# A change to a kernel

A Trainium2 kernel in Tile for eight cores. Each change is traced through the code before it is run; then its result is given, and at the end why.

## The inputs

From the reference program:

~~~python
D_MODEL = 1024
BATCH = 1
SEQ = 512
DEPTH = 2
HGRN_HEADS = 4
HGRN_DK = D_MODEL // (2 * HGRN_HEADS)
HGRN_DV = D_MODEL // (2 * HGRN_HEADS)
RET_HEADS = 4
RET_DK = D_MODEL // (2 * RET_HEADS)
RET_DV = D_MODEL // (2 * RET_HEADS)
LIN_CHUNK = 64
EVEN_COLS = [HGRN_HEADS * HGRN_DK, HGRN_HEADS * HGRN_DK, HGRN_HEADS * HGRN_DV, HGRN_HEADS * HGRN_DV,
             RET_HEADS * RET_DK, RET_HEADS * RET_DK, RET_HEADS * RET_DV, RET_HEADS * RET_DV]
EVEN_MIX_OUT = HGRN_HEADS * HGRN_DV + RET_HEADS * RET_DV
NSA_HD = 64
NSA_HEADS = D_MODEL // NSA_HD
NSA_KV_GROUPS = 2
CMP_BLOCK = 32
CMP_STRIDE = 16
SLC_BLOCK = 64
SLC_TOPN = 16
WINDOW = 512
Q_BLOCK = 128
KVW = NSA_KV_GROUPS * NSA_HD
ODD_COLS = [NSA_HEADS * NSA_HD, KVW, KVW, KVW, KVW, KVW, KVW, 3 * NSA_HEADS]
FFN_HIDDEN = ((8 * D_MODEL // 3 + 255) // 256) * 256
N_EVEN = (DEPTH + 1) // 2
N_ODD = DEPTH // 2
RMS_EPS = 1e-6
NEG_INF = -1e30
FORCE_SCORE = 1e9
kernel_name = "hgrn2_retention_nsa_hybrid"
def setup_float32(seed: int = 0) -> dict:
    key = jax.random.key(0)
    ks = jax.random.split(key, 20)
    f32 = jnp.float32
    w = lambda k, shape, fan_in: jax.random.normal(k, shape, f32) * (fan_in ** -0.5)
    gain = lambda k, shape: 1.0 + 0.02 * jax.random.normal(k, shape, f32)
    even_in = sum(EVEN_COLS)
    odd_in = sum(ODD_COLS)
    return {
        'x': jax.random.normal(ks[0], (BATCH, SEQ, D_MODEL), f32),
        'mix_norm': gain(ks[1], (DEPTH, D_MODEL)),
        'ffn_norm': gain(ks[2], (DEPTH, D_MODEL)),
        'final_norm': gain(ks[3], (D_MODEL,)),
        'even_w_in': w(ks[4], (N_EVEN, D_MODEL, even_in), D_MODEL),
        'hgrn_lower_bounds': 0.1 * jax.random.normal(ks[5], (N_EVEN + 1, HGRN_HEADS * HGRN_DK), f32),
        'hgrn_out_norm': gain(ks[6], (N_EVEN, HGRN_DV)),
        'ret_out_norm': gain(ks[7], (N_EVEN, RET_DV)),
        'even_w_out': w(ks[8], (N_EVEN, EVEN_MIX_OUT, D_MODEL), EVEN_MIX_OUT),
        'odd_w_in': w(ks[9], (N_ODD, D_MODEL, odd_in), D_MODEL),
        'cmp_pos_k': 0.1 * jax.random.normal(ks[10], (N_ODD, CMP_BLOCK, NSA_HD), f32),
        'cmp_pos_v': 0.1 * jax.random.normal(ks[11], (N_ODD, CMP_BLOCK, NSA_HD), f32),
        'cmp_w1_k': w(ks[12], (N_ODD, CMP_BLOCK * NSA_HD, NSA_HD), CMP_BLOCK * NSA_HD),
        'cmp_w2_k': w(ks[13], (N_ODD, NSA_HD, NSA_HD), NSA_HD),
        'cmp_w1_v': w(ks[14], (N_ODD, CMP_BLOCK * NSA_HD, NSA_HD), CMP_BLOCK * NSA_HD),
        'cmp_w2_v': w(ks[15], (N_ODD, NSA_HD, NSA_HD), NSA_HD),
        'odd_w_out': w(ks[16], (N_ODD, NSA_HEADS * NSA_HD, D_MODEL), NSA_HEADS * NSA_HD),
        'ffn_w_gate_up': w(ks[17], (DEPTH, D_MODEL, 2 * FFN_HIDDEN), D_MODEL),
        'ffn_w_down': w(ks[18], (DEPTH, FFN_HIDDEN, D_MODEL), FFN_HIDDEN),
    }
def setup_float32(seed=0):
    import zlib
    import numpy as np
    out = dict(_drawn_inputs(seed))
    spreads = {}
    factors = {'ffn_norm': 2.953,
     'final_norm': 9.016,
     'hgrn_lower_bounds': 8.0,
     'hgrn_out_norm': 6.027,
     'ret_out_norm': 6.029,
     'cmp_pos_k': 64.0,
     'cmp_pos_v': 8.0,
     'cmp_w1_k': 7.149,
     'cmp_w2_k': 7.677}
    for name, (base, spread) in spreads.items():
        noise = np.random.default_rng([zlib.crc32(name.encode()), seed]).standard_normal(out[name].shape)
        drawn = base * np.exp(spread * noise) if base else spread * noise
        out[name] = __import__('jax').numpy.asarray(drawn.astype(out[name].dtype))
    for name, factor in factors.items():
        out[name] = (out[name] * factor).astype(out[name].dtype)
    return out
def setup_inputs():
    return {k: jnp.asarray(v).astype(jnp.bfloat16) for k, v in setup_float32(0).items()}
~~~

## The kernel

This version passes the check below. Parts that the changes do not touch are left out, as marked.

~~~python
import numpy as np
import ml_dtypes
from concourse import bass, mybir
BF = mybir.dt.bfloat16
F32 = mybir.dt.float32
U8 = mybir.dt.uint8
ACT = mybir.ActivationFunctionType
ALU = mybir.AluOpType
AX = mybir.AxisListType
G = [list(range(8))]
NEG = -1e30
EPS = 1e-6
def input_shard_spec():
    return {
        "even_w_in": (None, None, "core_a"),
        "ffn_w_down": (None, ("core_a", "core_b", "hbm"), None),
    }
def bf16(a):
    return np.asarray(a, dtype=np.float32).astype(ml_dtypes.bfloat16)
def const_arrays():
    idx = np.arange(128)
    c = {}
# ... lines 23 to 83 left out
def kernel(tc, ins, outs):
    nc = tc.nc
    V, S, P, T, Y = nc.vector, nc.scalar, nc.gpsimd, nc.tensor, nc.sync
# ... lines 87 to 90 left out
    ) as rp, tc.psum_pool(name="ps", bufs=4) as pp:
        def sb(shape, dt, name, tag=None):
            return ap.tile(shape, dt, name=name, tag=tag or name)
        def wt(shape, dt, name):
            return wp.tile(shape, dt, name=name, tag=name)
        def tmp(shape, dt, tag, bufs=2):
            return rp.tile(shape, dt, name=tag, tag=tag, bufs=bufs)
        def ps(shape, dt=F32, tag="a"):
            return pp.tile(shape, dt, name="ps_" + tag, tag=tag)
        def dep(x, y):
            tc.add_manual_dep(
                x.ins, y.ins.name,
                mybir.DependencyInfo(mybir.DependencyClass.NoSync, mybir.DependencyReason.DATA), reason="order",
            )
        LE = "natural_log_exp_and_others"
        x_t = [sb([128, 1024], BF, "x_t%d" % i, "yr%d" % i if i < 3 else "res") for i in range(4)]
        xv = ins["x"][0].rearrange("(i p) d -> p i d", p=128)
        ident = wt([128, 128], BF, "ident")
# ... lines 109 to 123 left out
        def load_win(e, j):
            e.dma_start(
                out=win[:, j],
                in_=ins["even_w_in"][0, :, bass.ds(head * 128 + j * 512, 128)].rearrange("(k p) c -> p k c", p=128),
            )
# ... lines 129 to 148 left out
        def hold(src, *dsts):
            for d in dsts:
                V.tensor_copy(d, src[0:1, 0:1])
        def hold_ffn(src, gu, dn):
            hold(src, gu[0:1, 0, 0, 0:1], gu[0:1, 1, 0, 0:1], dn[0:1, 0, 0:1], dn[0:1, 2, 0:1])
        def load_ffn(l, after=None):
            gu = wt([128, 2, 8, 352], BF, f"gu{l}")
            dn = wt([128, 3, 1024], BF, f"dn{l}")
            if after is not None:
                hold_ffn(after, gu, dn)
            for j in range(2):
                Y.dma_start(
                    out=gu[:, j],
                    in_=ins["ffn_w_gate_up"][l, :, bass.ds(pid * 352 + j * 2816, 352)].rearrange(
                        "(k p) c -> p k c", p=128
                    ),
                )
            Y.dma_start(out=dn[:, 0:2], in_=ins["ffn_w_down"][l, 0:256, :].rearrange("(k p) c -> p k c", p=128))
            Y.dma_start(out=dn[0:96, 2], in_=ins["ffn_w_down"][l, 256:352, :])
            return gu, dn
        gu0, dn0 = load_ffn(0)
        wq = wt([128, 8, 128], BF, "wq")
        wcc = wt([128, 8, 128], BF, "wcc")
# ... lines 172 to 175 left out
        w2 = wt([128, 64], BF, "w2")
        pos = wt([32, 128], BF, "pos")
        caus = wt([128, 2, 128], BF, "caus")
        cmc = wt([128, 4, 31], BF, "cmc")
# ... lines 180 to 190 left out
        V.memset(epsc[:], EPS)
        def warm(n, rhs=None):
            rhs = wrm[:] if rhs is None else rhs
            p = ps([128, rhs.shape[-1]], F32, "b")
            for _ in range(n):
                T.matmul(p[:], ones[:, 0:128], rhs, start=True, stop=True)
# ... lines 197 to 199 left out
        V.memset(ATd[:], 0.0)
        ATo = sb([128, 2, 256], BF, "ATo")
        ATs = sb([128, 2, 128], BF, "ATs")
        m32 = sb([128, 4, 32], BF, "m32")
# ... lines 204 to 208 left out
        gix = [0, 18, 8, 26, 34]
        xnTh = [sb([128, 2, 512], BF, "xnT%d" % z, "hn%d" % z) for z in range(4)]
        xr = lambda k: xnTh[k // 2][:, k % 2]
        kq = sb([128, 2, 512], BF, "kq")
# ... lines 213 to 217 left out
        on = sb([128, 2], F32, "on")
        RP = 1024 * EPS
# ... lines 220 to 222 left out
        V.memset(epsx[:], RP)
        def sumsq(e, i, c0, c1, o):
            junk = tmp([128, 1024], BF, "junk")
            if e is S:
                S.activation(junk[:, c0:c1], x_t[i][:, c0:c1], ACT.Square, accum_out=ssx[:, o : o + 1])
            else:
                e.scalar_tensor_tensor(
                    junk[:, c0:c1], x_t[i][:, c0:c1], 1.0, x_t[i][:, c0:c1], ALU.mult, ALU.mult,
                    accum_out=ssx[:, o : o + 1],
                )
        def rstd_x(i):
            r, q = rsx[:, i : i + 1], ssx[:, i : i + 1]
            if i in (0, 2):
                if i:
                    P.tensor_scalar(r, q, ssx[:, 4:5], RP, ALU.add, ALU.add)
                else:
                    P.tensor_scalar(r, q, RP, None, ALU.add)
                P.tensor_tensor(r, r, mhalf[:, 0:1], ALU.pow)
            else:
                S.activation(r, q, ACT.Ln, bias=epsx[:])
                S.activation(r, r, ACT.Exp, scale=-0.5)
        def scale_x(i):
            V.tensor_scalar(xs[i][:], x_t[i][:], rsx[:, i : i + 1], 32.0, ALU.mult, ALU.mult)
        def xpose(z, k):
            zs = slice(z * 256, z * 256 + 256)
            pt = ps([128, 256], BF, "b" if k % 3 else "a")
            for i in range(2):
                T.transpose(pt[:, i * 128 : (i + 1) * 128], xs[2 * z + i][:, k * 128 : (k + 1) * 128], ident[:])
            if k > (5 if z else 2):
                S.activation(xr(k)[:, zs], pt[:], ACT.Copy, scale=gmf[:, k : k + 1])
            else:
                V.tensor_scalar(xr(k)[:, zs], pt[:], gmf[:, k : k + 1], None, ALU.mult)
        def clamp(o, p):
            V.tensor_scalar(o, p, -44.0, None, ALU.max)
        def sigm3(o, step, scale=1.0):
            if step == 1:
                S.activation(o, o, ACT.Ln, bias=1.0, scale=scale)
            else:
                S.activation(o, o, ACT.Exp, scale=-1.0)
        def projT(w, j0, j1, tag, rhs, kt=8):
            p = ps([j1 - j0, 512], F32, tag)
            for k in range(kt):
                T.matmul(p[:], w(k)[:, j0:j1], rhs(k), start=(k == 0), stop=(k == kt - 1))
            return p
        hz = [slice(0, 256), slice(256, 512)]
        sq = sb([128, 512], F32, "sq")
        sg = sb([128, 512], F32, "sg")
        sgn = sb([128, 512], F32, "sgn")
        hlT = sb([128, 4, 128], BF, "hlT")
        vt = sb([128, 4, 128], BF, "vt")
        qc = sb([128, 512], F32, "qc", "gqc")
        E = mybir.EngineType
        with tc.manual_schedule(engines={E.PE, E.DVE, E.Activation, E.Pool}):
            warm(10)
            sumsq(V, 0, 0, 1024, 0)
            sumsq(S, 1, 0, 1024, 1)
# ... lines 279 to 284 left out
            pgm = ps([128, 18], BF, "b")
            T.transpose(pgm[:], gmrA[:], ident[0:18, 0:18])
            V.tensor_copy(gmf[:, 0:18], pgm[:])
            sumsq(S, 3, 0, 1024, 3)
# ... lines 289 to 301 left out
            for t in range(3):
                sigm3(lbf[:, 0:1], t)
            for k in range(8):
                xpose(1, k)
                if k == 5:
                    V.tensor_scalar(lbf[:, 1:2], lbf[:, 0:1], -1.0, 1.0, ALU.mult, ALU.add)
                    V.tensor_tensor(e1[:, 3:4], lbf[:, 1:2], flags[:, 0:1], ALU.mult)
                    V.tensor_scalar(e1[:, 2:3], e1[:, 3:4], -1.0, None, ALU.mult)
                    V.scalar_tensor_tensor(e1[:, 4:5], lbf[:, 0:1], flags[:, 0:1], flags[:, 3:4], ALU.mult, ALU.add)
            def l_xpose(z):
                zs = slice(2 * z, 2 * z + 2)
                plt = ps([128, 2, 128], BF, "a")
                for i in range(2):
                    T.transpose(plt[:, i], Lf[:, (2 * z + i) * 128 : (2 * z + i + 1) * 128], ident[:])
                V.tensor_copy(hlT[:, zs], plt[:])
            def half_proj(z, p, j):
                for k in range(8):
                    T.matmul(p[:], win[:, j, k], xr(k)[:, hz[z]], start=(k == 0), stop=(k == 7))
            def v_proj(i):
                for k in range(8):
                    T.matmul(pv[:, i], xr(k)[:, i * 128 : (i + 1) * 128], win[:, 2, k], start=(k == 0), stop=(k == 7))
            def g_proj(k0, k1):
                for k in range(k0, k1):
                    T.matmul(pg[:], win[:, 3, k], xr(k), start=(k == 0), stop=(k == 7))
            pd, ex, xl, pa = {}, {}, {}, {}
            def lev_pe(n):
                pd[n] = ps([128, 4, 128], F32, "a")
                for i in range(4):
                    rhs = []
                    if n < 7:
                        rhs = [(i, n)]
                    elif n == 7:
                        rhs = [(i, 8 if i % 2 == 0 else 7)]
                    else:
                        rhs = [[(0, 8), (1, 9)], [(1, 8)], [(2, 7)], [(3, 7), (2, 9)]][i]
                    for z, (a, b) in enumerate(rhs):
                        T.matmul(pd[n][:, i], hlT[:, a], lev[:, b], start=(z == 0), stop=(z == len(rhs) - 1))
            def lev_exp(n):
                ex[n] = tmp([128, 512], BF, "ex", bufs=4)
                S.activation(ex[n][:], pd[n][:].rearrange("p i t -> p (i t)"), ACT.Exp)
            def lev_mul(n):
                xl[n] = tmp([128, 512], BF, "xl", bufs=4)
                for h in range(2):
                    sl = lambda t: t.rearrange("p (b h m) -> p b h m", h=2, m=1 << n)[:, :, h]
                    (V if h or n in VK else P).tensor_tensor(sl(xl[n][:]), sl(ex[n][:]), sl(kq[:, h]), ALU.mult)
# ... lines 347 to 381 left out
            def mm_ev(n):
                p = pa[n]
                if n == 8:
                    S.copy(ATo[:], p[:])
                elif n == 7:
                    V.tensor_copy(ATs[:], p[:])
# ... lines 388 to 394 left out
            VK = (6, 7, 4)
            kt1 = [tmp([128, 256], F32, "f1k") for z in range(2)]
            pq = [ps([128, 256], F32, "b") for z in range(2)]
            for j, p, dst in ((1, pf, sf), (0, pq, qc)):
# ... lines 399 to 401 left out
            pgm = ps([128, 26], BF, "b")
            T.transpose(pgm[:], gmrB[:], ident[0:26, 0:26])
            V.tensor_copy(gmf[:, 18:44], pgm[:])
            V.tensor_scalar(on[:, 0:1], gmf[:, 42:43], flags[:, 0:1], None, ALU.mult)
            V.scalar_tensor_tensor(on[:, 1:2], gmf[:, 43:44], flags[:, 1:2], on[:, 0:1], ALU.mult, ALU.add)
            pv = ps([128, 4, 128], F32, "b")
            h0, h1_ = hz
            gs = flags[:, 0:1]
            def lf(z):
                S.activation(Lf[:, hz[z]], sf[:, hz[z]], ACT.Ln, scale=e1[:, 3:4], bias=e1[:, 4:5])
                P.tensor_scalar(kt1[z][:], sf[:, hz[z]], e1[:, 2:3], e1[:, 3:4], ALU.mult, ALU.add)
            def sq_step(z, t):
                if t == 0:
                    S.activation(sq[:, hz[z]], qc[:, hz[z]], ACT.Exp, scale=-1.0)
                else:
                    sigm3(sq[:, hz[z]], t, gs)
            def kq0(z):
                V.scalar_tensor_tensor(kq[:, 0, hz[z]], pf[z][:], flags[:, 2:3], kt1[z][:], ALU.mult, ALU.add)
            def kq1(z):
                V.tensor_tensor(kq[:, 1, hz[z]], qc[:, hz[z]], sq[:, hz[z]], ALU.mult)
            sigm3(sf[:, h0], 0)
            sigm3(sf[:, h0], 1)
            sigm3(sf[:, h1_], 0)
            sigm3(sf[:, h0], 2)
            sigm3(sf[:, h1_], 1)
            lf(0)
            sigm3(sf[:, h1_], 2)
            sq_step(0, 0)
            lf(1)
# ... lines 431 to 446 left out
            LV = [8, 7, 5, 4, 3, 2, 1, 0, 6]
# ... lines 448 to 452 left out
            for n in LV[:3]:
                lev_exp(n)
            S.copy(vt[:], pv[:])
            lev_exp(4)
            lev_mul(8)
            mm_ev("d")
            def sg_step(t):
                if t == 0:
                    S.activation(sg[:], gc[:], ACT.Exp, scale=-1.0)
                else:
                    sigm3(sg[:], t)
            gk = 2
            for t in range(1, 10):
# ... lines 466 to 476 left out
                if t == 5:
                    po = [ps([128, 256], F32, "a") for z in range(2)]
                    T.matmul(po[0][:, 128:256], vt[:, 0], ATs[:, 0], start=True, stop=False)
                    T.matmul(po[1][:], vt[:, 0], ATo[:, 0], start=True, stop=False)
                    T.matmul(po[1][:], vt[:, 1], ATo[:, 1], start=False, stop=False)
                    T.matmul(po[1][:, 128:256], vt[:, 2], ATs[:, 1], start=False, stop=False)
                if t == 5:
# ... lines 484 to 487 left out
                if t in (6, 7):
                    warm(1, wrm[:, 0:256])
                if t == 8:
                    for g in range(4):
                        (V.tensor_copy if g % 2 else S.copy)(
                            ATd[32 * g : 32 * g + 32, :, 32 * g : 32 * g + 32], m32[32 * g : 32 * g + 32]
                        )
            for z in range(2):
                ktop = (P if z else V).tensor_tensor(sgn[:, hz[z]], gc[:, hz[z]], sg[:, hz[z]], ALU.mult)
            osend = sb([128, 8, 64], BF, "osend")
            osf = osend[:].rearrange("p s t -> p (s t)")
            osq = tmp([128, 512], BF, "b1k", bufs=4)
            ou = tmp([128, 512], F32, "f2k", bufs=4)
            rs = tmp([128, 512], F32, "f2k", bufs=4)
            pss = []
            for z in range(2):
# ... lines 504 to 506 left out
                S.activation(osq[:, zs], po[z][:], ACT.Square)
                V.scalar_tensor_tensor(ou[:, zs], po[z][:], on[:, 1:2], sgn[:, zs], ALU.mult, ALU.mult)
            for z in range(2):
                zs = hz[z]
# ... lines 511 to 513 left out
            for z in range(2):
                zs = hz[z]
                S.activation(rs[:, zs], rs[:, zs], ACT.Exp, scale=-0.5)
                V.tensor_tensor(osf[:, zs], ou[:, zs], rs[:, zs], ALU.mult)
        def finish(pieces, gi, name, table, defer=True):
            q = tmp([128, 8, 64], BF, "b1k", bufs=4)
            hs = [sb([128, 2, 64], BF if defer else F32, name + "_hs%d" % z, ("hs%d" if defer else "hsf%d") % z) for z in range(4)]
            pss = ps([128, 64], F32, "b")
            pj = []
            for j in range(4):
                p = pieces(j)
                pj.append(p)
                g0 = gix[gi] + 2 * j
                hl = V.tensor_tensor(
                    hs[j][:], p[:], gmf[:, g0 : g0 + 2].unsqueeze(2).to_broadcast([128, 2, 64]), ALU.mult
                )
                a = S.activation(q[:, 2 * j : 2 * j + 2], p[:], ACT.Square)
            if gi == 4:
                return q, hs
            for k in range(8):
                T.matmul(pss[:], ones[:], q[:, k], start=(k == 0), stop=(k == 7))
            warm(NW[gi], q[:].rearrange("p k t -> p (k t)"))
            r = tmp([128, 64], F32, "nr")
            a = S.activation(r[:], pss[:], ACT.Ln, bias=epsc[:], scale=1.0 / 1024)
            if table is not None:
                dep(a, table)
            last = S.activation(r[:], r[:], ACT.Exp, scale=-0.5)
            if not defer:
                hf = hs
                hs = [sb([128, 2, 64], BF, name + "_hb%d" % z, "hs%d" % z) for z in range(4)]
                for z in range(4):
                    V.tensor_tensor(hs[z][:], hf[z][:], r[:].unsqueeze(1).to_broadcast([128, 2, 64]), ALU.mult)
                r = None
            hn, rr = gather(hs, r, name)
            res = sb([128, 2, 8, 64], BF, name + "_res", "res")
            for j in range(4):
                js = slice(2 * j, 2 * j + 2)
                dep(V.tensor_copy(res[:, 0, js], pj[j][:]), hl)
                V.tensor_tensor(res[:, 1, js], pj[j][:], res[:, 0, js], ALU.subtract)
            return res, hn, rr, last
        NW = {1: 0, 2: 0, 3: 0}
        def gather(hs, r, name):
            hn = [sb([128, 2, 512], BF, name + "_%d" % z, "hn%d" % z) for z in range(4)]
            rr = None if r is None else sb([128, 512], F32, name + "_rr", "sf")
            so = [t[:] for t in hn] + ([] if r is None else [rr[:]])
            with tc.collective(replica_groups=G, shared_outs=so, sems=len(so)) as cc:
                incs = [
                    cc.remote_dma_broadcast_einops(
                        hn[z][:], hs[z][:], remote_sem=cc.sems[z], repeat="R p k t -> S p k (R t)"
                    )
                    for z in range(4)
                ]
                if r is not None:
                    incs.append(
                        cc.remote_dma_broadcast_einops(rr[:], r[:], remote_sem=cc.sems[4], repeat="R p t -> S p (R t)")
                    )
                for z in range(len(so)):
                    cc.wait_inc(cc.sems[z], incs[z], acquire=[so[z]])
            return (lambda k: hn[k // 2][:, k % 2]), rr
        def residual(j, res, after=None):
            p = ps([128, 2, 64], F32, "a")
            for i in range(2):
                m_ = T.matmul(
                    p[:].rearrange("p n t -> p (n t)"), ident[:], res[:, i, 2 * j : 2 * j + 2].rearrange("p n t -> p (n t)"),
                    start=(i == 0), stop=False,
                )
                if after is not None:
                    dep(m_, after)
            return p
        def outproj(osend, wo, name, res):
            rc = sb([128, 8, 64], BF, name + "_rc", "rc")
            with tc.collective(replica_groups=G, shared_outs=[rc[:]], sems=1) as cc:
                inc = cc.remote_dma_broadcast_einops(rc[:], osend[:], remote_sem=cc.sems[0], rearrange="R p S t -> S p R t")
                cc.wait_inc(cc.sems[0], inc, acquire=[rc[:]])
            pre = []
            for j in range(4):
                if res is not xo:
                    pre.append(residual(j, res))
                    continue
                p = ps([128, 2, 64], F32, "a")
                for i in range(2):
                    n = 2 * j + i
                    T.matmul(p[:, i], res[:, n * 128 : (n + 1) * 128], ident[0:64, 0:64], start=(i == 0), stop=False)
                pre.append(p)
            def pieces(j):
                p = pre[j]
                for n in (2 * j, 2 * j + 1):
                    for k in range(8):
                        T.matmul(
                            p[:, n % 2], wo[:, k, n * 128 : (n + 1) * 128], rc[:, k],
                            start=False, stop=(k == 7 and n % 2 == 1),
                        )
                return p
            return pieces
        def ffn(hn, rr, gu, dn, name, after, res):
            act = sb([128, 3, 512], BF, name + "_act", "act")
            pre = S.preload_act_table(ACT.Silu)
            dep(pre, after)
            gp = [ps([min(128, 352 - m * 128), 512], F32, "a") for m in range(3)]
            up = [ps([min(128, 352 - m * 128), 512], F32, "b") for m in range(3)]
            for k0, k1 in ((0, 2), (2, 4), (4, 8)):
                for m in range(3):
                    c0, c1 = m * 128, min(352, m * 128 + 128)
                    for j, pp_ in ((0, gp), (1, up)):
                        for k in range(k0, k1):
                            T.matmul(pp_[m][:], gu[:, j, k, c0:c1], hn(k), start=(k == 0), stop=(k == 7))
            for m in range(3):
                n = min(128, 352 - m * 128)
                s = tmp([128, 512], F32, "sig_s")
                u = tmp([128, 512], F32, "f2k", bufs=4)
                V.tensor_tensor(s[:n], gp[m][:], rr[:n], ALU.mult)
                a = S.activation(s[:n], s[:n], ACT.Silu)
                dep(a, pre)
                V.tensor_tensor(u[:n], up[m][:], rr[:n], ALU.mult)
                V.tensor_tensor(act[:n, m], u[:n], s[:n], ALU.mult)
            le = S.preload_act_table_set(LE)
            dep(le, a)
            PC = ((0, 2), (2, 4), (4, 6), (6, 7), (7, 8))
            where = {n: (j, n - a_) for j, (a_, b_) in enumerate(PC) for n in range(a_, b_)}
# ... lines 633 to 636 left out
            def down(n, m):
                if n not in pn:
                    pn[n] = ps([128, 8, 64], F32, "a" if n % 2 else "b")
                T.matmul(pn[n][:], dn[: kk[m], m, n * 128 : (n + 1) * 128], act[: kk[m], m], start=(m == 0), stop=(m == 2))
                if m == 2:
                    j, i = where[n]
                    if n % 2:
                        V.tensor_copy(ys[j][:, :, i], pn[n][:])
                    else:
                        S.copy(ys[j][:, :, i], pn[n][:])
            for n in range(4):
                down(n, 0)
                down(n, 1)
            for n in range(4):
                down(n, 2)
            for n in range(4, 7):
                for m in range(3):
                    down(n, m)
            for h in range(2):
                p = ps([128, 4, 64], F32, "ba"[h])
                for m in range(3):
                    T.matmul(
                        p[:], dn[: kk[m], m, 896:1024], act[: kk[m], m, 256 * h : 256 * h + 256],
                        start=(m == 0), stop=(m == 2),
                    )
                (V.tensor_copy if h else S.copy)(ys[4][:, 4 * h : 4 * h + 4, 0], p[:])
            with tc.collective(replica_groups=G, shared_outs=[t[:] for t in yr], sems=5) as cc:
                incs = [
                    cc.remote_dma_broadcast_einops(
                        yr[j][:], ys[j][:], remote_sem=cc.sems[j], rearrange="R p S n t -> S p R n t"
                    )
                    for j in range(5)
                ]
                for j in range(5):
                    cc.wait_inc(cc.sems[j], incs[j], acquire=[yr[j][:]])
            prev = [None]
            def pieces(j):
                p = residual(j, res, prev[0])
                for i in range(1 if j < 3 else 2):
                    o = p[:] if j < 3 else p[:, i]
                    y = yr[j + i]
                    for r in range(8):
                        prev[0] = T.matmul(
                            o, ident[:], y[:, r] if j < 3 else y[:, r, 0], start=False, stop=(r == 7 and (j < 3 or i == 1))
                        )
                return p
            return pieces, le
        def emit_out(q, hs, table):
            fs = [sb([128, 256], BF, "fs%d" % z) for z in range(2)]
            frt = wp.tile([128, 2, 8, 352], BF, name="frt", tag="gu0")
# ... lines 687 to 689 left out
            for z in range(2):
                for h in range(2):
                    for w in range(2):
                        T.transpose(pt[z][h * 64 : h * 64 + 64, w], hs[2 * h + z][:, w], ident[:])
            for h in range(2):
                for k in range(8):
                    T.matmul(pc[h * 64 : h * 64 + 64], q[:, k], ones[:, 0:1], start=(k == 0), stop=(k == 7))
            r = tmp([128, 1], F32, "nrc")
            a = S.activation(r[:], pc[:], ACT.Ln, bias=epsc[:], scale=1.0 / 1024)
            dep(a, table)
            S.activation(r[:], r[:], ACT.Exp, scale=-0.5)
            for z in range(2):
                pf_ = pt[z][:].rearrange("p a b -> p (a b)")
                if z:
                    V.tensor_scalar(fs[z][:], pf_, r[:], None, ALU.mult)
                else:
                    S.activation(fs[z][:], pf_, ACT.Copy, scale=r[:])
# ... lines 707 to 717 left out
        op0 = outproj(osend, wo0, "o0", xo)
        warm(5, osq[:])
        h1, hn, rr, last = finish(op0, 1, "n1", None)
        hold(hn(0), w1[0:1, 0, 0:1], w1[64:65, 0, 64:65], w2[0:1, 0:1], w2[64:65, 0:1])
        hold(hn(0), wcc[0:1, 0, 0:1], wcc[0:1, 0, 64:65], wk[0:1, 0, 0:1], wk[0:1, 0, 64:65], wq[0:1, 0, 0:1])
        hold(hn(0), wv[0:1, 0, 0:1], wv[0:1, 0, 64:65], wv[0:1, 0, 128:129])
        def ocols(dst, off, n):
            Y.dma_start(out=dst, in_=ow[:, bass.ds(off, n)].rearrange("(k p) c -> p k c", p=128))
        ocols(wcc[:, :, 0:64], grp * 64 + 1024, 64)
        ocols(wcc[:, :, 64:128], grp * 64 + 1152, 64)
        ocols(wk[:, :, 0:64], grp * 64 + 1280, 64)
        ocols(wk[:, :, 64:128], grp * 64 + 1536, 64)
        ocols(wq[:], pid * 128, 128)
        ocols(wv[:, :, 0:64], grp * 64 + 1408, 64)
        ocols(wv[:, :, 64:128], grp * 64 + 1664, 64)
        ocols(wv[:, :, 128:134], pid * 6 + 1792, 6)
        Y.dma_start(out=w1[0:64, :, 0:64], in_=ins["cmp_w1_k"][0].rearrange("(l d) h -> d l h", d=64))
        Y.dma_start(out=w1[64:128, :, 64:128], in_=ins["cmp_w1_v"][0].rearrange("(l d) h -> d l h", d=64))
        Y.dma_start(out=w2[0:64], in_=ins["cmp_w2_k"][0])
        Y.dma_start(out=w2[64:128], in_=ins["cmp_w2_v"][0])
        Y.dma_start(out=pos[:, 0:64], in_=ins["cmp_pos_k"][0])
        Y.dma_start(out=pos[:, 64:128], in_=ins["cmp_pos_v"][0])
        Y.dma_start(out=caus[:], in_=c["caus"][:])
        Y.dma_start(out=cmc[:], in_=c["cmc"][:])
        Y.dma_start(out=cmct[:], in_=c["cmct"][:])
        Y.dma_start(out=valid[:], in_=c["valid"][:])
        Y.dma_start(out=qa[64:70], in_=c["qaug"][bass.ds(pid, 1)].rearrange("o p h t -> p (o h) t"))
        Y.dma_start(out=kas[64:70], in_=c["kaug"][:])
        Y.dma_start(out=kaw[64:70], in_=c["kaug"][:])
        Y.dma_start(out=kca[64:70], in_=c["kcaug"][:])
        pieces, le = ffn(hn, rr, gu0, dn0, "f0", last, h1)
        h2, hn, rr, last = finish(pieces, 2, "n2", le)
        wo1 = wt([128, 8, 1024], BF, "wo1")
        hold(hn(0), wo1[0:1, 0, 0:1])
        Y.dma_start(out=wo1[:], in_=ins["odd_w_out"][0].rearrange("(k p) c -> p k c", p=128))
        gu1, dn1 = load_ffn(1, hn(0))
        ptp = ps([128, 32], BF, "b")
        T.transpose(ptp[:], pos[:], ident[0:32, 0:32])
        posT = sb([128, 32], BF, "posT")
        V.tensor_copy(posT[:], ptp[:])
        pb = ps([128, 1], F32, "b")
        for l in range(32):
            T.matmul(pb[:], w1[:, l], posT[:, l : l + 1], start=(l == 0), stop=(l == 31))
        posb = sb([128, 2], F32, "posb")
        V.tensor_copy(posb[:, 0:1], pb[:])
        rhl = sb([1, 2, 512], BF, "rhl")
        rcol = sb([128, 4], F32, "rcol")
        kvc = sb([128, 512], BF, "kvc")
        vs = sb([128, 4, 65], BF, "vs")
        vw = sb([128, 4, 65], BF, "vw")
        dep(P.memset(vs[:], 1.0), ktop)
        dep(P.memset(vw[:], 1.0), ktop)
        vca = sb([31, 65], BF, "vca")
        dep(P.memset(vca[:], 1.0), ktop)
        gates = sb([128, 4, 6], F32, "gates")
        xh = sb([128, 2, 31], F32, "xh")
        hid = sb([128, 31], BF, "hid")
        oacc = sb([128, 2, 4, 64], F32, "oacc")
        oo = sb([128, 4, 128], BF, "oo")
        K = 70
        units = [(0, "s"), (0, "w"), (1, "s"), (1, "w")]
        NU = len(units)
        sc, mx, pr, tp, pT, pov = {}, {}, {}, {}, {}, {}
        blk = [0, 1, 3, 6]
        def a_pe(u):
            hd, br = units[u]
            ka = kas if br == "s" else kaw
            t02 = ps([128, 512], F32, "a")
            t1 = ps([128, 256], F32, "b")
            t3 = ps([128, 512], F32, "a")
            sc[u] = [t02[:, 384:512], t1[:], t02[:, 0:384], t3[:]]
            for i in range(4):
                n = (i + 1) * 128
                T.matmul(sc[u][i], qa[:K, hd, i * 128 : n], ka[:K, 0:n], start=True, stop=False)
                T.matmul(sc[u][i][:, i * 128 : n], ident[:], caus[:, 0], start=False, stop=True)
        def a_red(u):
            mx[u] = tmp([128, 4], F32, "mneg", bufs=3)
            for i in range(4):
                V.tensor_reduce(mx[u][:, i : i + 1], sc[u][i], AX.X, ALU.max, negate=True)
        def a_exp(u):
            pr[u] = tmp([128, 10, 128], BF, "pr")
            for i in range(4):
                S.activation(
                    pr[u][:, blk[i] : blk[i] + i + 1], sc[u][i].rearrange("p (b k) -> p b k", k=128), ACT.Exp,
                    bias=mx[u][:, i : i + 1],
                )
        def b_pe(u):
            tp[u] = [ps([128, 6, 128], BF, "b"), ps([128, 4, 128], BF, "b")]
            for i in range(4):
                for k in range(i + 1):
                    T.transpose(tp[u][i // 3][:, blk[i] + k if i < 3 else k], pr[u][:, blk[i] + k], ident[:])
        def b_ev(u):
            pT[u] = tmp([128, 10, 128], BF, "pT")
            (S.copy if u else V.tensor_copy)(pT[u][:, 0:6], tp[u][0][:])
            V.tensor_copy(pT[u][:, 6:10], tp[u][1][:])
        def c_pe(u):
            po = pov[u] = ps([128, 4, 65], F32, "b")
            va = vs if units[u][1] == "s" else vw
            for i in range(4):
                for kt in range(i + 1):
                    T.matmul(po[:, i], pT[u][:, blk[i] + kt], va[:, kt], start=(kt == 0), stop=(kt == i))
        def weigh(o, po, gi):
            rec = tmp([128, 4], F32, "rec")
            V.reciprocal(rec[:], po[:, :, 64])
            V.tensor_tensor(rec[:], rec[:], gates[:, :, gi], ALU.mult)
            V.tensor_tensor(o, po[:, :, 0:64], rec[:].unsqueeze(2).to_broadcast([128, 4, 64]), ALU.mult)
        def c_tail(u):
            weigh(oacc[:, units[u][0]], pov[u], units[u][0] * 3 + 1)
        def x_pe():
            sc["c"] = ps([128, 8, 32], F32, "b")
            for j in range(8):
                o = sc["c"][:, j, 0:31]
                i = j % 4
                T.matmul(o, qa[:K, j // 4, i * 128 : (i + 1) * 128], kca[:K], start=True, stop=False)
                T.matmul(o, ident[:], cmc[:, i], start=False, stop=True)
        def x_red():
            m = tmp([128, 8], F32, "mnegc", bufs=1)
            V.tensor_reduce(m[:], sc["c"][:, :, 0:31], AX.X, ALU.max, negate=True)
            pr["c0"] = tmp([128, 8, 31], F32, "pc", bufs=1)
            V.tensor_tensor(pr["c0"][:], sc["c"][:, :, 0:31], m[:].unsqueeze(2).to_broadcast([128, 8, 31]), ALU.add)
        def x_exp():
            pr["c"] = tmp([128, 8, 31], BF, "pce", bufs=1)
            S.activation(pr["c"][:], pr["c0"][:], ACT.Exp)
        def xb_pe():
            for hd in range(2):
                tp["c%d" % hd] = ps([31, 4, 128], BF, "b")
                for i in range(4):
                    T.transpose(tp["c%d" % hd][:, i], pr["c"][:, hd * 4 + i], ident[:])
        def xb_ev():
            pT["c"] = tmp([31, 8, 128], BF, "pTc", bufs=1)
            S.copy(pT["c"][:, 0:4], tp["c0"][:])
            V.tensor_copy(pT["c"][:, 4:8], tp["c1"][:])
        def xc_pe():
            for hd in range(2):
                po = pov["c%d" % hd] = ps([128, 4, 65], F32, "b")
                for i in range(4):
                    T.matmul(po[:, i], pT["c"][:, hd * 4 + i], vca[:], start=True, stop=True)
        def v_part(j):
            pv = ps([128, 2, 134], F32, "b")
            for i in range(2):
                for k in range(8):
                    t0 = 128 * (2 * j + i)
                    T.matmul(pv[:, i], hn(k)[:, t0 : t0 + 128], wv[:, k], start=(k == 0), stop=(k == 7))
            return pv
        def v_ev(j, pv):
            for i in range(2):
                r_ = rcol[:, 2 * j + i : 2 * j + i + 1]
                S.activation(vw[:, 2 * j + i, 0:64], pv[:, i, 64:128], ACT.Copy, scale=r_)
            V.tensor_tensor(
                vs[:, 2 * j : 2 * j + 2, 0:64], pv[:, :, 0:64],
                rcol[:, 2 * j : 2 * j + 2].unsqueeze(2).to_broadcast([128, 2, 64]), ALU.mult,
            )
            gj = gates[:, 2 * j : 2 * j + 2]
            V.tensor_tensor(gj, pv[:, :, 128:134], rcol[:, 2 * j : 2 * j + 2].unsqueeze(2).to_broadcast([128, 2, 6]), ALU.mult)
            clamp(gj, gj)
        with tc.manual_schedule(engines={E.PE, E.DVE, E.Activation}):
            pk = ps([128, 512], F32, "a")
            pq = ps([128, 512], F32, "a")
            for half in range(2):
                for p, w in ((pk, wk), (pq, wq)):
                    for k in range(4 * half, 4 * half + 4):
                        T.matmul(p[:], w[:, k], hn(k), start=(k == 0), stop=(k == 7))
            fk = tmp([128, 512], F32, "f2k", bufs=4)
            fq = tmp([128, 512], F32, "f2k", bufs=4)
            V.tensor_tensor(kas[0:64], pk[0:64], rr[0:64], ALU.mult)
            S.copy(fk[64:128], pk[64:128])
            V.scalar_tensor_tensor(qa[0:64, 0], pq[0:64], 0.125, rr[0:64], ALU.mult, ALU.mult)
            S.mul(fq[64:128], pq[64:128], 0.125)
            P.tensor_tensor(kaw[0:64], fk[64:128], rr[64:128], ALU.mult)
            P.tensor_tensor(qa[0:64, 1], fq[64:128], rr[64:128], ALU.mult)
            P.tensor_copy(rhl[:, 0], rr[0:1])
            P.tensor_tensor(rhl[:, 1], rr[0:1], rhl[:, 0], ALU.subtract)
            pc = ps([128, 512], F32, "b")
            def c_proj(k0, k1):
                for k in range(k0, k1):
                    T.matmul(pc[:], wcc[:, k], hn(k), start=(k == 0), stop=(k == 7))
            c_proj(0, 4)
            a_pe(0)
            a_red(0)
            a_exp(0)
            c_proj(4, 8)
            a_pe(1)
            V.tensor_tensor(kvc[:], pc[:], rr[:], ALU.mult)
            a_red(1)
            a_exp(1)
            b_pe(0)
            b_ev(0)
            ph = ps([128, 31], F32, "b")
            for l in range(32):
                T.matmul(ph[:], w1[:, l], kvc[:, bass.ds(l, 31, step=16)], start=(l == 0), stop=(l == 31))
            V.tensor_scalar(xh[:, 0], ph[:], posb[:, 0:1], None, ALU.add)
            clamp(xh[:, 1], xh[:, 0])
            b_pe(1)
            b_ev(1)
            a_pe(2)
            a_red(2)
            for t in range(3):
                sigm3(xh[:, 1], t)
            prc = ps([128, 4], F32, "b")
            for i in range(4):
                for z in range(2):
                    T.matmul(
                        prc[:, i : i + 1], rhl[:, z, i * 128 : (i + 1) * 128], ones[0:1, 0:1], start=(z == 0), stop=(z == 1)
                    )
            S.copy(rcol[:], prc[:])
            a_exp(2)
            pv0 = v_part(0)
            V.tensor_tensor(hid[:], xh[:, 0], xh[:, 1], ALU.mult)
            v_ev(0, pv0)
            pkv = ps([64, 2, 64], F32, "b")
            T.matmul(pkv[0:64, 0, 0:31], w2[0:64], hid[0:64], start=True, stop=True)
            T.matmul(pkv[0:31, 1], hid[64:128], w2[64:128], start=True, stop=True)
            S.copy(kca[0:64], pkv[0:64, 0, 0:31])
            S.copy(vca[:, 0:64], pkv[0:31, 1])
            a_pe(3)
            a_red(3)
            pv1 = v_part(1)
            a_exp(3)
            v_ev(1, pv1)
            for t in range(3):
                sigm3(gates[:], t)
            b_pe(2)
            b_ev(2)
            x_pe()
            c_pe(0)
            x_red()
            x_exp()
            c_tail(0)
            c_pe(1)
            om0 = tmp([128, 4, 64], F32, "f1k")
            weigh(om0[:], pov[1], 2)
            P.tensor_tensor(oacc[:, 0], oacc[:, 0], om0[:], ALU.add)
            V.tensor_tensor(
                gates[:].rearrange("p i (h b) -> p i h b", b=3)[:, :, :, 0],
                gates[:].rearrange("p i (h b) -> p i h b", b=3)[:, :, :, 0],
                valid[:].unsqueeze(2).to_broadcast([128, 4, 2]), ALU.mult,
            )
            b_pe(3)
            b_ev(3)
            xb_pe()
            xb_ev()
            c_pe(2)
            c_tail(2)
            xc_pe()
            rc2 = tmp([128, 2, 4], F32, "rc2", bufs=1)
            for hd in range(2):
                V.reciprocal(rc2[:, hd], pov["c%d" % hd][:, :, 64])
            for hd in range(2):
                V.tensor_tensor(rc2[:, hd], rc2[:, hd], gates[:, :, hd * 3], ALU.mult)
            oms = [tmp([128, 4, 64], F32, "f2k", bufs=4) for hd in range(2)]
            for hd in range(2):
                V.tensor_tensor(
                    oms[hd][:], pov["c%d" % hd][:, :, 0:64], rc2[:, hd].unsqueeze(2).to_broadcast([128, 4, 64]), ALU.mult
                )
            P.tensor_tensor(oacc[:, 1], oacc[:, 1], oms[1][:], ALU.add)
            V.tensor_tensor(oo[:, :, 0:64], oacc[:, 0], oms[0][:], ALU.add)
            c_pe(3)
            warm(3, pT[3][:, 6:10].rearrange("p b k -> p (b k)"))
            om1 = tmp([128, 4, 64], F32, "f2k", bufs=4)
            weigh(om1[:], pov[3], 5)
            V.tensor_tensor(oo[:, :, 64:128], oacc[:, 1], om1[:], ALU.add)
        pt = ps([128, 4, 128], BF, "b")
        for i in range(4):
            T.transpose(pt[:, i], oo[:, i], ident[:])
        osend2 = sb([128, 8, 64], BF, "osend2")
        warm(2, oo[:].rearrange("p i t -> p (i t)"))
        V.tensor_copy(osend2[:].rearrange("p s t -> p (s t)"), pt[:].rearrange("p i t -> p (i t)"))
        h3, hn, rr, last = finish(outproj(osend2, wo1, "o1", h2), 3, "n3", None)
        pieces, le = ffn(hn, rr, gu1, dn1, "f1", last, h3)
        q, hs = finish(pieces, 4, "n4", le)
        emit_out(q, hs, le)
~~~

## The check

Each version is built for the chip and then run in the instruction-level simulator with its race detector on. The run must end, and the outputs must be finite and agree with the reference within bounds. A version can fail by a data race, a semaphore race, a deadlock, NaN or inf, wrong values, a read of memory that it has not written, or a refusal by the build. The simulator fills memory that was never written with NaN and refuses most reads of bytes that still belong to an earlier tile. Tile gives a tile its slot at its first write; tiles of one tag take their slots in the order in which the code first writes them, while other ready work may be reordered; a deadlock over slots is found when the kernel is built. The race detector takes semaphore waits and drains, with what follows from them, as order. Queue order serves between TensorE's matmuls and transposes, except in the row-tile case below; on another engine it does not order a compute instruction's write after an earlier compute instruction's read, whatever the distance. It also counts as data races, when nothing orders them, two engines on one PSUM bank and 32-partition quadrant, reads included; two matmuls from different row tiles of one tiling mode into one bank and quadrant; and two Pool instructions in which different Q7 cores both read or both write the same 16 partitions, the cores being counted from each operand's start partition. A wait on an engine's compute instruction covers its earlier compute instructions. Most reads of SBUF or PSUM bytes last written under another tensor's name are refused, padding included.

## Change 1, to the kernel above

~~~diff
--- before.py
+++ after.py
@@ -605,7 +605,7 @@
                         )
                 return p
             return pieces
-        def ffn(hn, rr, gu, dn, name, after, res):
+        def ffn(hn, rr, gu, dn, name, after, res, mid=None):
             act = sb([128, 3, 512], BF, name + "_act", "act")
             pre = S.preload_act_table(ACT.Silu)
             dep(pre, after)
@@ -660,6 +660,8 @@
                         start=(m == 0), stop=(m == 2),
                     )
                 (V.tensor_copy if h else S.copy)(ys[4][:, 4 * h : 4 * h + 4, 0], p[:])
+            if mid is not None:
+                mid()
             with tc.collective(replica_groups=G, shared_outs=[t[:] for t in yr], sems=5) as cc:
                 incs = [
                     cc.remote_dma_broadcast_einops(
@@ -745,16 +747,17 @@
         Y.dma_start(out=kas[64:70], in_=c["kaug"][:])
         Y.dma_start(out=kaw[64:70], in_=c["kaug"][:])
         Y.dma_start(out=kca[64:70], in_=c["kcaug"][:])
-        pieces, le = ffn(hn, rr, gu0, dn0, "f0", last, h1)
+        posT = sb([128, 32], BF, "posT")
+        def pos_t():
+            ptp = ps([128, 32], BF, "b")
+            T.transpose(ptp[:], pos[:], ident[0:32, 0:32])
+            V.tensor_copy(posT[:], ptp[:])
+        pieces, le = ffn(hn, rr, gu0, dn0, "f0", last, h1, pos_t)
         h2, hn, rr, last = finish(pieces, 2, "n2", le)
         wo1 = wt([128, 8, 1024], BF, "wo1")
         hold(hn(0), wo1[0:1, 0, 0:1])
         Y.dma_start(out=wo1[:], in_=ins["odd_w_out"][0].rearrange("(k p) c -> p k c", p=128))
         gu1, dn1 = load_ffn(1, hn(0))
-        ptp = ps([128, 32], BF, "b")
-        T.transpose(ptp[:], pos[:], ident[0:32, 0:32])
-        posT = sb([128, 32], BF, "posT")
-        V.tensor_copy(posT[:], ptp[:])
         pb = ps([128, 1], F32, "b")
         for l in range(32):
             T.matmul(pb[:], w1[:, l], posT[:, l : l + 1], start=(l == 0), stop=(l == 31))
@@ -782,10 +785,10 @@
         def a_pe(u):
             hd, br = units[u]
             ka = kas if br == "s" else kaw
-            t02 = ps([128, 512], F32, "a")
-            t1 = ps([128, 256], F32, "b")
+            t01 = ps([128, 384], F32, "b")
+            t2 = ps([128, 384], F32, "a")
             t3 = ps([128, 512], F32, "a")
-            sc[u] = [t02[:, 384:512], t1[:], t02[:, 0:384], t3[:]]
+            sc[u] = [t01[:, 0:128], t01[:, 128:384], t2[:], t3[:]]
             for i in range(4):
                 n = (i + 1) * 128
                 T.matmul(sc[u][i], qa[:K, hd, i * 128 : n], ka[:K, 0:n], start=True, stop=False)
@@ -846,7 +849,7 @@
         def xb_ev():
             pT["c"] = tmp([31, 8, 128], BF, "pTc", bufs=1)
             S.copy(pT["c"][:, 0:4], tp["c0"][:])
-            V.tensor_copy(pT["c"][:, 4:8], tp["c1"][:])
+            S.copy(pT["c"][:, 4:8], tp["c1"][:])
         def xc_pe():
             for hd in range(2):
                 po = pov["c%d" % hd] = ps([128, 4, 65], F32, "b")
@@ -907,12 +910,12 @@
                 T.matmul(ph[:], w1[:, l], kvc[:, bass.ds(l, 31, step=16)], start=(l == 0), stop=(l == 31))
             V.tensor_scalar(xh[:, 0], ph[:], posb[:, 0:1], None, ALU.add)
             clamp(xh[:, 1], xh[:, 0])
+            a_pe(2)
+            for t in range(3):
+                sigm3(xh[:, 1], t)
+            a_red(2)
             b_pe(1)
             b_ev(1)
-            a_pe(2)
-            a_red(2)
-            for t in range(3):
-                sigm3(xh[:, 1], t)
             prc = ps([128, 4], F32, "b")
             for i in range(4):
                 for z in range(2):
@@ -924,20 +927,20 @@
             pv0 = v_part(0)
             V.tensor_tensor(hid[:], xh[:, 0], xh[:, 1], ALU.mult)
             v_ev(0, pv0)
+            pv1 = v_part(1)
+            v_ev(1, pv1)
+            a_pe(3)
+            a_red(3)
             pkv = ps([64, 2, 64], F32, "b")
             T.matmul(pkv[0:64, 0, 0:31], w2[0:64], hid[0:64], start=True, stop=True)
             T.matmul(pkv[0:31, 1], hid[64:128], w2[64:128], start=True, stop=True)
             S.copy(kca[0:64], pkv[0:64, 0, 0:31])
             S.copy(vca[:, 0:64], pkv[0:31, 1])
-            a_pe(3)
-            a_red(3)
-            pv1 = v_part(1)
+            b_pe(2)
+            b_ev(2)
             a_exp(3)
-            v_ev(1, pv1)
             for t in range(3):
                 sigm3(gates[:], t)
-            b_pe(2)
-            b_ev(2)
             x_pe()
             c_pe(0)
             x_red()
@@ -972,7 +975,7 @@
             P.tensor_tensor(oacc[:, 1], oacc[:, 1], oms[1][:], ALU.add)
             V.tensor_tensor(oo[:, :, 0:64], oacc[:, 0], oms[0][:], ALU.add)
             c_pe(3)
-            warm(3, pT[3][:, 6:10].rearrange("p b k -> p (b k)"))
+            warm(6, pT[3][:, 6:10].rearrange("p b k -> p (b k)"))
             om1 = tmp([128, 4, 64], F32, "f2k", bufs=4)
             weigh(om1[:], pov[3], 5)
             V.tensor_tensor(oo[:, :, 64:128], oacc[:, 1], om1[:], ALU.add)
@@ -980,7 +983,7 @@
         for i in range(4):
             T.transpose(pt[:, i], oo[:, i], ident[:])
         osend2 = sb([128, 8, 64], BF, "osend2")
-        warm(2, oo[:].rearrange("p i t -> p (i t)"))
+        warm(4, oo[:].rearrange("p i t -> p (i t)"))
         V.tensor_copy(osend2[:].rearrange("p s t -> p (s t)"), pt[:].rearrange("p i t -> p (i t)"))
         h3, hn, rr, last = finish(outproj(osend2, wo1, "o1", h2), 3, "n3", None)
         pieces, le = ffn(hn, rr, gu1, dn1, "f1", last, h3)
~~~

### Trace

1. The hunks, in diff order.
 - `ffn` signature: new argument `mid=None`.
 - `ffn` body: `mid()` is called after the last `ys[4]` copy and before the collective.
 - `pos_t`: the transpose of `pos` into `ptp` (tag "b", 1 bank) and the copy to `posT` [128,32] move into f0.
 - `a_pe`: `t01` [128,384] F32 under "b" holds blocks 0 and 1. `t2` [128,384] and `t3` [128,512] are under "a". Before it was `t02` "a", `t1` "b", `t3` "a".
 - `xb_ev`: the second half moves from V to S.
 - `a_pe(2)`, `sigm3(xh)` and `a_red(2)` move ahead of `b_pe(1)`/`b_ev(1)`.
 - `v_part(1)`/`v_ev(1)` move ahead of `a_pe(3)`. `pkv` now follows `a_pe(3)`/`a_red(3)`. `b_pe(2)`/`b_ev(2)` move ahead of `a_exp(3)` and the gates `sigm3`.
 - `warm(3)` becomes `warm(6)`, and `warm(2)` becomes `warm(4)`.

2. `pos_t`: is `pos` written before the transpose? `Y.dma_start(out=pos[:, 0:64]...)` and the `64:128` load stand above the `ffn` call, and both write `pos` by name. `posT` is written by `V.tensor_copy(posT[:], ptp[:])` before `T.matmul(pb[:], w1[:, l], posT...)`. `ptp` is bf16, like its input, with shapes [32,128] to [128,32]. PE may wait for that load, but the loads ahead of it on Y need only the `hold` copies and earlier work, none of it after f0. The second `ffn` gets `mid=None`. Closed.

3. `a_pe` accumulation: does a later start damage an earlier block? For i=0, start on `t01[:,0:128]`, then the `caus` matmul with `start=False`. For i=1, start on `t01[:,128:384]` clears the bank's bits, but block 0 is already complete and its data stays. The Trainium skill's PSUM page says that only bits are cleared. 384 F32 is 1536 B, inside a 2 KiB bank. Closed.

4. `t01` readers: the V reductions for i=0..3 precede all four S exponentials in the code. Reduce(1) and exp(0) touch one tensor's bank, and same-bank pairs of two engines within a tensor are serialized. The two halves of `xb_ev` are both on S, each from its own PSUM tile. The operands are legal.

5. PSUM tag counts must be run per engine, because the block is `manual_schedule(engines={E.PE, E.DVE, E.Activation})`. Each of those engines follows code order, but they drift relative to one another. `bufs=4` gives four "a" and four "b" slots. `tmp` defaults to `bufs=2`, so `pr` and `pT` have two slots each.

6. First trips.
 - `pc` takes a "b". `a_pe(0)` takes one "b", released by `a_exp(0)`. `a_pe(1)` takes one "b".
 - `kvc` releases `pc`, and `a_exp(1)` releases `t01` of unit 1.
 - `b_pe(0)` takes two "b", released by `b_ev(0)`, which writes `pT[0]`. `ph` is then released by the `xh` add.
 No wait here points to later PE work.

7. Middle trip.
 - `a_pe(2)` takes one "b" and two "a". `b_pe(1)` takes two "b", making three live.
 - `b_ev(1)` writes `pT[1]`. Both `pT` slots are now occupied, since `pT[0]` is read only by `c_pe(0)` and `pT[1]` only by `c_pe(1)`.
 - `prc` could be the fourth "b".
 - `a_exp(2)` needs a `pr` slot; `pr[0]` went with `b_pe(0)` and `pr[1]` with `b_pe(1)`, both earlier on PE. It releases unit 2's `t01`.
 Nothing loops here either. For `mneg`, three buffers serve `mx[3]` as the fourth, and `mx[0]` ended with `a_exp(0)`.

8. `v_part(0)` and `v_part(1)` take one "b" each and are released by `v_ev`. `rcol` is written by `S.copy(rcol[:], prc[:])` before either. `hid` is written before the `pkv` matmuls, and `w2` is loaded earlier.

9. Last trip, PE order: `a_pe(3)`, `pkv`, `b_pe(2)`, `x_pe`, `c_pe(0)`. The "b" tiles are `t01` of unit 3, `pkv`, `tp[2][0]`, `tp[2][1]`, `sc["c"]`, `pov[0]`. `pkv` is released by its two S copies, which precede `b_ev(2)` on Activation. That leaves `t01`, `tp[2][0]`, `tp[2][1]` and `sc["c"]`, four slots in use. `pov[0]` is the fifth.

10. Can one of the four be released before `c_pe(0)`?
 - `tp[2][0]` needs `(S.copy if u else V.tensor_copy)(pT[u][:, 0:6], tp[u][0][:])`, with u=2 an S copy. It is the first write of `pT[2]`, the third tile of a two-slot tag. Both slots are held, by `pT[0]` until `c_pe(0)` and by `pT[1]` until `c_pe(1)`. The copy therefore waits for `c_pe(0)`.
 - `tp[2][1]` needs `V.tensor_copy(pT[u][:, 6:10], tp[u][1][:])`, which writes the same slotless `pT[2]`.
 - `t01` of unit 3 is read last by `a_exp(3)` on Activation, which now stands after `b_ev(2)`. It sits behind the blocked S copy.
 - `sc["c"]` is released by `x_red` on DVE, which is behind the V copy of `b_ev(2)`.
 None is released. `c_pe(0)` waits for a "b" slot while all four holders wait for `c_pe(0)`.

11. Does the same count close for the old order, where `b_ev(2)` also preceded `c_pe(0)`? There `a_exp(3)` and `v_ev(1)` stood ahead of `b_ev(2)`, so unit 3's "b" tile was already released. `tp[2][0]`, `tp[2][1]`, `sc["c"]` and `pov[0]` made exactly four. `c_pe(0)` ran, released `pT[0]`, and `b_ev(2)` continued. The move of `a_exp(3)` behind `b_ev(2)` adds the fifth tile, so the model fits both versions.

12. Could Pool or another engine break the cycle? The only consumers of these tiles are S and V instructions, and both engines are in the manual set. Reordering is not available.

13. Remaining places: `warm(6)` and `warm(4)` each use one "b" tile and repeat `start=True` matmuls of 512 columns. Their inputs `pT[3]` and `oo` are written. Nothing new is read.

14. Weighing: data order, accumulation and operand legality hold up. The slot cycle between `c_pe(0)` and `b_ev(2)`, with unit 3's `t01` held behind it, is fixed by engine order and occurs on every schedule. The build's slot assignment should meet it before any simulation. The forecast is a deadlock.

Verdict before the run: it deadlocks (chance of passing: 4 in 100).

### Result

The version deadlocked.

~~~text
concourse.bass_interp.DeadlockException: Deadlock detected!
Tile pT_1453 (needed by I-1454, InstTensorCopy from kernel.py::814) is waiting for a slot of tag 'pT' (without tag= or offset=, a tile's tag is its name) of pool 'r' (bufs=2); all of that tag's slots are held by pT_1288, pT_1357.
Tile ps_b_1481 (needed by I-1482, InstMatmult from kernel.py::821) is waiting for a slot of tag 'b' of pool 'ps' (bufs=4); all of that tag's slots are held by ps_b_1420, ps_b_1441, ps_b_1442, ps_b_1464.
Tile ps_a_1632 (needed by I-1633, InstMatmult from kernel.py::576) is waiting for a slot of tag 'a' of pool 'ps' (bufs=4); all of that tag's slots are held by ps_a_1421, ps_a_1422, ps_a_1626, ps_a_1629.
If the tiles on a line above must be live at the same time, raise bufs= for their tag or give some of them another tag.
Core 0, ins I-1457, InstActivation from kernel.py::803 deadlocked waiting for instruction I-1454, InstTensorCopy from kernel.py::814 to start in instruction I-1457
Core 0, ins I-1458, InstActivation from kernel.py::803 deadlocked waiting for instruction I-1457, InstActivation from kernel.py::803 to start in instruction I-1458
Core 0, ins I-1459, InstActivation from kernel.py::803 deadlocked waiting for instruction I-1458, InstActivation from kernel.py::803 to start in instruction I-1459
Core 0, ins I-1461, InstActivation from kernel.py::261 deadlocked waiting for instruction I-1460, InstActivation from kernel.py::803 to start in instruction I-1461
Core 0, ins I-1462, InstActivation from kernel.py::259 deadlocked waiting for instruction I-1461, InstActivation from kernel.py::261 to complete in instruction I-1462
Core 0, ins I-1463, InstActivation from kernel.py::261 deadlocked waiting for instruction I-1462, InstActivation from kernel.py::259 to complete in instruction I-1463
Core 0, ins I-1483, InstMatmult from kernel.py::821 deadlocked waiting for instruction I-1482, InstMatmult from kernel.py::821 to start in instruction I-1483
[cut]
~~~

## Trying a fix

Step 10 found this fault: `pT_1453` waits for `pT_1288` and `pT_1357`, and `c_pe(0)` waits for tag 'b', where `ps_b_1420` is unit 3's `t01`, held by the blocked `a_exp(3)`. The repair puts `a_exp(3)` before `b_ev(2)` and keeps the new TensorE order.

~~~diff
--- before.py
+++ after.py
@@ -938,6 +938,6 @@
             S.copy(vca[:, 0:64], pkv[0:31, 1])
             b_pe(2)
+            a_exp(3)
             b_ev(2)
-            a_exp(3)
             for t in range(3):
                 sigm3(gates[:], t)
~~~

`a_exp(3)` takes the `pr` slot freed by `b_pe(1)` and releases all of unit 3's PSUM tiles. At `c_pe(0)` only the two `tp[2]` tiles, `sc["c"]` and `pov[0]` need tag 'b': four slots, none spare. `c_pe(0)` then frees `pT[0]` for `b_ev(2)`. The gates still follow `b_ev(2)`, but their first reader is `c_tail(0)`. The remaining risk is a race or left-out line hidden behind the deadlock, for instance around `pos_t`. Chance of passing: 90 in 100.

The patched version passed the check.

The run confirms that the slot cycle is gone and that the other hunks pass together; none was tested alone, and the patched version was not run on a chip. The patch cures the fault for the check. It gives up one part of the change, `b_ev(2)` ahead of `a_exp(3)` on Activation. Calling `c_pe(0)` before `x_pe()` would also leave four "b" tiles, by the count alone.

## Why change 1 failed

In a manual schedule each engine that it names keeps the code order, so a first write that waits for a slot also holds the later reads on its engine, and with them the slots that those reads would release. Before the change `a_exp(3)` stood ahead of `b_ev(2)`: its "b" tile was free by then, and `c_pe(0)` found the fourth slot.

On a chip. The build stops while the instructions are being ordered, so no program exists and nothing reaches a chip.

The trace in hindsight. The forecast was right. Steps 9 and 10 decided it, and both hold: five "b" tiles are wanted against four slots while units 0 and 1 hold the pT slots. Step 11 holds too, and the patched version bears it out: with `a_exp(3)` ahead of `b_ev(2)` the count fits again. The deadlock did not test the checks of data order, accumulation and operands in steps 2, 3, 4, 8 and 13; the passing run of the patched version agrees with them. The finding rested on no left-out lines.

To carry over. When a change moves instructions inside a manual schedule, recount the live tiles of each tag at every first write. Include the tiles whose last reader now stands behind an instruction that itself waits for a slot.
